# A change to a kernel

A Trainium2 kernel in raw Bass. Each change is traced through the code before it is run; then its result is given, and at the end why.

## The inputs

From the reference program:

~~~python
D_MODEL = 1024
BATCH = 1
SEQ = 256
DEPTH = 1
DA_HEADS = 8
DA_HEAD_DIM = 64
DA_V_DIM = 2 * DA_HEAD_DIM
DA_QK_W = DA_HEADS * 2 * DA_HEAD_DIM
DA_V_W = DA_HEADS * DA_V_DIM
Q_BLOCK = 128
DIL_PAIRS = ((128, 1), (512, 4), (2048, 16))
DIL_HEADS_PER_GROUP = 4
DIL_HEADS = DIL_HEADS_PER_GROUP * len(DIL_PAIRS)
DIL_HEAD_DIM = 64
DIL_W = DIL_HEADS * DIL_HEAD_DIM
DIL_OUT_W = DIL_HEADS_PER_GROUP * DIL_HEAD_DIM
N_BRANCH = 2
IN_COLS = 2 * DA_QK_W + DA_V_W + 3 * DIL_W + N_BRANCH * D_MODEL
ROPE_THETA = 500000.0
ROT_DIM = 16
D_FF = 2816
EPS = 1e-6
NEG = -1e30
N_META = 16
D_HY = 512
HY_GROUPS = 8
HY_SHORT = 3
HY_EMB = 33
HY_BANDS = (HY_EMB - 1) // 2
HY_FFN = 64
HY_TARGET = 1e-2
HY_DECAY_HI = 0.3
HY_DECAY_LO = 1.5
D_RG = 1024
RG_HEADS = 8
RG_HEAD_DIM = D_RG // RG_HEADS
RG_CONV = 4
RG_C = 8.0
PEER_HEADS = 8
N_KEYS = 128
N_EXPERTS = N_KEYS * N_KEYS
D_KEY = 256
D_HALF = D_KEY // 2
PEER_TOPK = 16
PEER_CHUNK = 16
D_IN = 3 * D_HY + 2 * D_RG + 2 * D_MODEL
def setup_inputs(seed=0):
    out = dict(first_inputs(seed))
    for name, value in second_inputs(seed + 1).items():
        if name != "x":
            out[name + "_2"] = value
    return out
def setup_inputs(seed=0):
    import zlib
    import numpy as np
    out = dict(_drawn_inputs(seed))
    spreads = {}
    factors = {'g_final_2': 8.287,
     'g_mix_2': 2.815,
     'b_gate_2': 7.675,
     'hy_conv_b_2': 2.895,
     'hy_b1_2': 2.889,
     'hy_freq_2': 8.0,
     'rg_gate_b_2': 27.47,
     'g_ffn_2': 30.728,
     'rg_conv_b_2': 6.03}
    for name, (base, spread) in spreads.items():
        noise = np.random.default_rng([zlib.crc32(name.encode()), seed]).standard_normal(out[name].shape)
        drawn = base * np.exp(spread * noise) if base else spread * noise
        out[name] = __import__('jax').numpy.asarray(drawn.astype(out[name].dtype))
    for name, factor in factors.items():
        out[name] = (out[name] * factor).astype(out[name].dtype)
    return out
~~~

## The kernel

This version passes the check below. Parts that the changes do not touch are left out, as marked.

~~~python
import math
from contextlib import ExitStack
import numpy as np
import concourse.bass as bass
from concourse import mybir
F32 = mybir.dt.float32
F32R = mybir.dt.float32r
I32 = mybir.dt.int32
U32 = mybir.dt.uint32
BF16 = mybir.dt.bfloat16
ALU = mybir.AluOpType
ACT = mybir.ActivationFunctionType
AX = mybir.AxisListType
P = 128
D = 1024
KT = D // P
T = 256
NM = 16
L = T + NM
FF = 2816
FT = FF // P
EPS = 1e-6
DA_H = 8
DH = 64
DIL = ((1, 64), (4, 64), (16, 64))
DIL_H = 4
# ... lines 27 to 31 left out
HYT = HY // P
# ... lines 33 to 37 left out
NK = 128
NA = 96
N_EARLY = 48
TOPK = 16
ROWS = ((0, 1, 16, 0), (1, 4, 8, 16), (4, 16, 4, 40))
PAIRS = 88
NS = 6
NW = 3
EARLY = 4
CW = 1024
# ... lines 48 to 54 left out
START, N_CHUNKS = {}, 0
for _name, _n in STAGES:
    START[_name] = N_CHUNKS
# ... lines 58 to 60 left out
def _split_plan():
    by, hi, lo, before, slot = [], [], [], [], []
    turn, kind = 0, None
    made = {"hi": 0, "pool": 0, "dve": 0}
    for name, n in STAGES:
        for r in range(n):
# ... lines 67 to 69 left out
                who = None
            elif (name, r) in BY_POOL:
# ... lines 72 to 78 stand in the diff
            elif name == "experts" and r >= 2 * NA and (r == n - 1 or r > 2 * NA and r % 2 == 0):
                who = "dve"
# ... lines 81 to 103 left out
COL, N_COLS = {}, 0
# ... lines 105 to 118 left out
def build(nc, x_d, meta_d, pos_d, stream_d, cols_d, w1_d, w2_d, w3_d, zt_d, decay_d, dft_d, idft_d, mask_d, sq_d, keys_d, out_d):
    with ExitStack() as ctx:
# ... lines 121 to 126 left out
        def sem(name):
            return ctx.enter_context(nc.semaphore(name))
        ring = sb("ring", [P, NS, CW])
# ... lines 130 to 139 left out
        small = sb("small", [P, 256])
# ... lines 141 to 146 left out
        ring_lo = over("ring_lo", "ring", 0, [P, NS, CW])
# ... lines 148 to 157 left out
        class Space:
            def __init__(self, base, at=0):
                self.base, self.at = base, at
            def take(self, *shape):
                n = int(np.prod(shape))
                piece = self.base[:, self.at:self.at + n]
                self.at += n
                assert self.at <= self.base.shape[1], (self.at, self.base.shape)
                if len(shape) == 2:
                    piece = piece.rearrange("p (a b) -> p a b", a=shape[0])
                if len(shape) == 3:
                    piece = piece.rearrange("p (a b c) -> p a b c", a=shape[0], b=shape[1])
                return piece
        def col(name, n=0):
            at = COL[name] + n
# ... lines 173 to 177 left out
        FW_T = P + NM
        dft, dft_end = s.take(2, 2, FW_T), s.take(FW_T)
        idft, idft_other, idft_end = s.take(2, T), s.take(2, P), s.take(T)
# ... lines 181 to 186 left out
        iota = s.take(NK)
        place_hot, row_weight = [pair_of(s.take(128)), pair_of(swap)], [pair_of(s.take(64)), pair_of(small[:, 0:64])]
        io16 = s.take(TOPK)
# ... lines 190 to 199 left out
        arg, turn, hdn = s.take(L), s.take(L), s.take(L)
# ... lines 201 to 208 left out
        first = s.at
# ... lines 210 to 227 left out
        eps_half, eps_full, spare = small[:, 240:241], small[:, 241:242], small[:, 242:243]
# ... lines 229 to 265 left out
        spots = s.take(4, 2, PH * TOPK)
        spot_b = s.take(2, 2, PH * TOPK // 2).bitcast(BF16)
        key_b = s.take(2, 2 * PH * TOPK // 2).bitcast(BF16)
        assert s.at <= TOP_AT + 42 * NK
        gates_all = arena[:, :].rearrange("p (e t) -> p e t", t=T)
        x_tok = arena[:, 0:2 * D].rearrange("p (a d) -> p a d", a=2)
        sum_t = small[:, 198:204].rearrange("p (a b) -> p a b", a=2)
        sq_out = sq.rearrange("p k l -> p (k l)")[:, 0:4 * 512].rearrange("p (a d) -> p a d", a=4)
        sums_of = small[:, 192:198].rearrange("p (a b) -> p a b", a=2)
# ... lines 275 to 280 stand in the diff
        h_hi, h_lo = sem("h_hi"), sem("h_lo")
        oa_hi, oa_lo, merged_hi, merged_lo = sem("oa_hi"), sem("oa_lo"), sem("merged_hi"), sem("merged_lo")
        gg_hi, gg_lo, merged2_hi, merged2_lo = sem("gg_hi"), sem("gg_lo"), sem("merged2_hi"), sem("merged2_lo")
# ... lines 284 to 290 stand in the diff
        ssq_ready, std_ready = sem("ssq_ready"), sem("std_ready")
        rstd_ready, rstd_spread = sem("rstd_ready"), sem("rstd_spread")
        sub_rstd, sub_spread = sem("sub_rstd"), sem("sub_spread")
        early_hi, early_lo, early_scaled = sem("early_hi"), sem("early_lo"), sem("early_scaled")
# ... lines 295 to 301 stand in the diff
        lam_prod, lam_sum, lam_exp = sem("lam_prod"), sem("lam_sum"), sem("lam_exp")
# ... lines 303 to 317 left out
        conv_out, hy_ready = sem("conv_out"), sem("hy_ready")
        rg_gated, rg_tanh, rg_den, rg_sqrt, rg_ready, decay_ready = (
            sem("rg_gated"), sem("rg_tanh"), sem("rg_den"), sem("rg_sqrt"), sem("rg_ready"), sem("decay_ready"))
        merged2_ready = sem("merged2_ready")
        lam_e, sp_ready, rg_rate = sem("lam_e"), sem("sp_ready"), sem("rg_rate")
        pq_copied, sc_out, sc_copied = sem("pq_copied"), sem("sc_out"), sem("sc_copied")
        cv_ready, ce_ready, ew_ready, ew_turned, ewt_ready = (
            sem("cv_ready"), sem("ce_ready"), sem("ew_ready"), sem("ew_turned"), sem("ewt_ready"))
# ... lines 326 to 332 stand in the diff
        N_SMALL, N_CONST = 5, 18
        def acc(n):
            return ps[:, n // 2, (n % 2) * T:(n % 2 + 1) * T]
        def token_tiles(w):
            return ((P, slice(0, 2)), (NM, slice(2, 3)))[:1 if w == T else 2]
# ... lines 338 to 347 left out
        def hi_part(c):
            if c >= START["experts"]:
                return peer_hi[:, SLOT[c], :]
            if SLOT[c] >= 2 * NW:
                return low_hi[:, SLOT[c] - 2 * NW, :]
            return main_hi[:, SLOT[c], :] if SLOT[c] < NW else more_hi[:, SLOT[c] - NW, :]
# ... lines 354 to 403 left out
        def _(sp):
            def part(n):
                sp.dma_start(x[:, 2 * n:2 * n + 2, NM:L], x_d[:, 2 * n:2 * n + 2, :]).then_inc(loaded_part[n], 16)
# ... lines 407 to 417 stand in the diff
                chunk(c)
            sp.dma_start(posi.bitcast(I32), pos_d).then_inc(loaded_pos, 16)
            whole = (N_CHUNKS - NS) // NS
            with sp.Fori(0, whole) as i:
                for m in range(NS):
                    sp.wait_ge(chunk_done, i * NS + (m + 1))
                    sp.dma_start(ring[:, m, :], stream_d[bass.ds(i * NS + (NS + m), 1), :, :].rearrange("a p n -> p (a n)")).then_inc(landed[m], 16)
            for c in range(NS + whole * NS, N_CHUNKS):
                sp.wait_ge(chunk_done, c - NS + 1)
                sp.dma_start(ring[:, c % NS, :], stream_d[c]).then_inc(landed[c % NS], 16)
            for t in range(2):
                for b, made in enumerate((out_act, out_dve)):
                    sp.wait_ge(made, 4 * (t + 1))
                    sp.dma_start(out_d[:, 4 * b:4 * b + 4, t * P:(t + 1) * P], h[:, 4 * b:4 * b + 4, NM + t * P:NM + (t + 1) * P]).then_inc(stored, 16)
            sp.wait_ge(stored, 16 * 4)
        @block.gpsimd
        def _(pool):
            def lo(c, i=0, his=0, los=0):
                if LO[c] > 1:
                    pool.wait_ge(lo_pool, later(LO[c] - 1, i, los))
                pool.wait_ge(hi_ready, later(HI[c], i, his))
                nc.gpsimd.tensor_tensor(ring_lo[:, c % NS, :], ring[:, c % NS, :], hi_part(c).bitcast(F32), ALU.subtract).then_inc(lo_pool, 1)
            def run(c, n):
                with pool.Fori(0, n // NS) as i:
                    for m in range(NS):
                        lo(c + m, i, NS, NS)
# ... lines 444 to 467 stand in the diff
            run(START["qk"] + 4, START["gates"] - START["qk"] - 4)
            run(START["gates"], START["proj_b"] - START["gates"])
            run(START["proj_a"], START["ffn2"] - START["proj_a"])
            ffn(START["ffn2"], 0)
# ... lines 472 to 475 left out
            for n, c in enumerate(OWN_CHUNKS):
                pool.wait_ge(landed[c % NS], 16 * (c // NS + 1))
                if BEFORE[c] is not None:
                    pool.wait_ge(chunk_done, BEFORE[c] + 1)
                nc.gpsimd.tensor_copy(hi_part(c), ring[:, c % NS, :]).then_inc(own_hi, 1)
                pool.wait_ge(own_hi, n + 1)
                pool.wait_ge(lo_pool, LO[c] - 1)
                nc.gpsimd.tensor_tensor(ring_lo[:, c % NS, :], ring[:, c % NS, :], hi_part(c).bitcast(F32), ALU.subtract).then_inc(lo_pool, 1)
# ... lines 484 to 486 left out
                lo(START["gl"] + n)
# ... lines 488 to 497 stand in the diff
                for m in (0, 2, 4):
# ... lines 499 to 505 left out
        def _(act_e):
            steps = [0]
            def link(ins):
                steps[0] += 1
                ins.then_inc(act_step, 1)
# ... lines 511 to 516 stand in the diff
                act_e.wait_ge(ssq_ready, sums_before(n) + 1)
                for p, c in token_tiles(w):
                    ins = A(root_t[0:p, c], ps[0:p, 6, c], ACT.Sqrt, scale=(4.0 if half else 1.0) / D, bias=(eps_half if half else eps_full)[0:p, :])
                ins.then_inc(std_ready, 1)
            def sqrt_table():
                A(spare, eps_full, ACT.Sqrt)
            def scaled_hi(n, k, name):
                A(h_parts[0][:, k, NM:L], real(x, k), ACT.Copy, scale=col(name, k)).then_inc(h_hi, 1)
                squared_in(n, k, real(x, k))
            def token_roots(f, base):
                def summed(n, src, into):
                    A(squares_tok[:, n, :], src, ACT.Square, accum_out=into).then_inc(tok_summed, 1)
                    if n:
                        act_e.wait_ge(tok_summed, 3 * f + n + 1)
                        act_e.wait_ge(part_ready, 2 * f + n)
                        A(root_t[:, n - 1:n], into, ACT.Sqrt, scale=4.0 / D, bias=sums_of[:, n - 1, 2:3]).then_inc(tok_std, 1)
# ... lines 533 to 538 left out
                A(y_tok[:, 1, 512:1024], by_token(1, 1), ACT.Copy, scale=rstd_t[:, 1:2]).then_inc(y_scaled_act, 1)
            def hi(c, i=0, step=0):
                act_e.wait_ge(landed[c % NS], later(16 * (c // NS + 1), i, step // NS * 16))
                if BEFORE[c] is not None:
                    act_e.wait_ge(chunk_done, later(BEFORE[c] + 1, i, step))
                A(hi_part(c), ring[:, c % NS, :], ACT.Copy).then_inc(hi_ready, 1)
            todo = [0]
            def hi_to(c):
                for n in range(todo[0], c + 1):
                    if BY[n] and n not in OWN_CHUNKS:
                        hi(n)
                todo[0] = c + 1
            def input_hi(ready, w=T):
                for k in range(KT):
# ... lines 553 to 570 stand in the diff
            A(spare, eps_full, ACT.Silu)
            hi_to(5)
            def ffn(f, base):
                def one(n, buf):
                    act_e.wait_ge(scaled, n)
# ... lines 576 to 585 left out
                if f == 0:
                    act_e.dma_start(x[:, :, 0:NM], meta_d).then_inc(loaded_small, 16)
# ... lines 588 to 591 left out
                    for m in range(2, 12):
# ... lines 593 to 596 left out
                        elif m == 4:
                            act_e.dma_start(decay[0:NM, 2, :, :], decay_d[0:NM, 2, :, :]).then_inc(loaded_const, 16)
                            act_e.dma_start(idft, idft_d[:, 0, :, :]).then_inc(loaded_const, 16)
                        elif m in (6, 8):
                            odd = m // 2 - 3
                            for a in range(2):
# ... lines 603 to 609 stand in the diff
                            act_e.dma_start(dft_end[2 * NM * d:2 * NM * d + NM, P:FW_T], dft_d[0:NM, 2, d, P:FW_T]).then_inc(loaded_const, 16)
                            act_e.dma_start(idft_end[2 * NM * d:2 * NM * d + NM, :], idft_d[0:NM, 1, d, :]).then_inc(loaded_const, 16)
                        elif m == 5:
# ... lines 613 to 615 left out
                        elif m in (7, 11):
                            act_e.wait_ge(flt_arg, m // 4)
                            A(hdn[0:FW, :], arg[0:FW, :], ACT.Sin).then_inc(flt_sin, 1)
# ... lines 619 to 627 left out
            token_roots(0, START["ffn1"])
            hi_to(START["qk"] + 3)
# ... lines 630 to 632 left out
            hi_to(START["qk"] + 4)
            root(2, T)
            hi_to(START["qk"] + 5)
            def between(n):
                if n == 0:
                    act_e.wait_ge(lam_sum, 1)
                    A(small[:, 4:6], ps[:, 1, 0:2], ACT.Exp).then_inc(lam_exp, 1)
                    act_e.wait_ge(lam_e, 1)
                    A(small[:, 16:32], small[:, 32:48], ACT.Exp, scale=-1.0).then_inc(lam_exp, 1)
            for n in range(28):
                hi_to(START["qk"] + n + 5)
                between(n)
            hi_to(START["vd"] + 4)
            act_e.wait_ge(chunk_done, START["vd"])
            act_e.wait_ge(r_kept, 2)
            for b in range(4):
                A(va[:, b // 2, (b % 2) * 512:(b % 2 + 1) * 512], ps[:, b, :], ACT.Copy, scale=rstd_t[:, b // 2:b // 2 + 1]).then_inc(va_copied, 1)
            hi_to(START["gates"] + 2)
            act_e.wait_ge(chunk_done, START["gates"])
            for b in range(4):
                c0, cn = (b % 2) * 512, (512, 256)[b % 2]
                A(vd[:, b // 2, c0:c0 + cn], ps[:, 4 + b, 0:cn], ACT.Copy, scale=rstd_t[:, b // 2:b // 2 + 1]).then_inc(vd_copied, 1)
            def da_exps(hd):
# ... lines 656 to 658 left out
                for c in range(2):
                    for q in range(2):
                        A(da_p[:, hd % 2, 2 * c + q, :], ps[:, 2 * (hd % 2) + c, q * T:(q + 1) * T], ACT.Exp,
                          bias=small[:, 48 + 8 * (hd % 2) + 2 * c + q:49 + 8 * (hd % 2) + 2 * c + q],
                          accum_out=small[:, 80 + 8 * (hd % 2) + 2 * c + q:81 + 8 * (hd % 2) + 2 * c + q]).then_inc(da_exp, 1)
            da_exps(0)
            for hd in range(DA_H):
# ... lines 666 to 671 left out
                A(da_at[:, hd % 2, :], ps[:, 6, :], ACT.Copy).then_inc(da_tcopied, 1)
            def dl_exps(j):
                act_e.wait_ge(dl_nbias, 2 * (j + 1))
                o = 98 + 10 * (j % 2)
                for q in range(2):
                    A(dl_p[j % 2][:, :, q, :], dl_p[j % 2][:, :, q, :], ACT.Exp, bias=small[:, o + q:o + 1 + q],
                      accum_out=small[:, o + 6 + q:o + 7 + q]).then_inc(dl_exp, 1)
# ... lines 679 to 750 left out
            for n in range(12):
                part = (2, 1, 0)[n // 4] * HYT + n % 4
# ... lines 753 to 846 left out
            def beside(e):
                at = 4 * joins(e)
# ... lines 849 to 873 left out
            def tokens_out(t):
                act_e.wait_ge(xt_turned, t + 1)
                for b in range(2):
                    A(x_tok[:, t, b * 512:(b + 1) * 512], ps[:, 6 + b, :], ACT.Copy).then_inc(xt_ready, 1)
# ... lines 878 to 890 left out
            def out_of(t):
                for j in range(4):
                    if j == 0:
                        act_e.wait_ge(tok_turned, 2 * t + 1)
                    A(h[:, j, NM + t * P:NM + (t + 1) * P], turned_back(t, 0, j), ACT.Copy, scale=col(NORMS[8], j)).then_inc(out_act, 1)
            def scaled_token(t, b):
                act_e.wait_ge(tok_rstd, 4 + t + 1)
                piece = x_tok[:, t, b * 512:(b + 1) * 512]
                A(piece, piece, ACT.Copy, scale=rstd_t[:, t:t + 1]).then_inc(tok_scaled_act, 1)
            for n, (t, b) in enumerate(((0, 0), (0, 1), (1, 1))):
                act_e.wait_ge(xt_added, (1, 2, 4)[n])
# ... lines 902 to 908 stand in the diff
            out_of(1)
        @block.vector
        def _(dve):
# ... lines 912 to 936 left out
            def keep_rstd(n):
                inverse_root(n, T)
                V.tensor_copy(rstd_out[:, 0:T], rstd(T)).then_inc(r_kept, 1)
                dve.wait_ge(r_kept, n // 2 + 1)
# ... lines 941 to 960 left out
            def residual_by_token(f, base, name):
# ... lines 962 to 969 left out
                V.tensor_scalar(sums_of[:, 1, 2:3], sums_of[:, 1, 0:1], 4.0 / D, 4.0 * EPS, ALU.mult, ALU.add).then_inc(part_ready, 1)
                def scale(t, b):
                    piece = y_tok[:, t, b * 512:(b + 1) * 512]
                    V.tensor_scalar(piece, piece, rstd_t[:, t:t + 1], None, ALU.mult).then_inc(y_scaled, 1)
# ... lines 974 to 981 left out
            def early_low(seen, k, parts, src, name):
                dve.wait_ge(early_hi, seen + k + 1)
                V.scalar_tensor_tensor(parts[1][:, k, :], src, col(name, k), parts[0][:, k, :].bitcast(F32), ALU.mult, ALU.subtract).then_inc(early_lo, 1)
            def scaled_lo(use, k, name):
                dve.wait_ge(h_hi, use * KT + k + 1)
                V.scalar_tensor_tensor(h_parts[1][:, k, NM:L], real(x, k), col(name, k), h_parts[0][:, k, NM:L].bitcast(F32), ALU.mult, ALU.subtract).then_inc(h_lo, 1)
# ... lines 988 to 995 left out
            def input_lo(use, w=T):
                for k in range(KT):
                    dve.wait_ge(h_hi, use * KT + k + 1)
                    V.tensor_tensor(h_parts[1][:, k, L - w:L], h[:, k, L - w:L], h_parts[0][:, k, L - w:L].bitcast(F32), ALU.subtract).then_inc(h_lo, 1)
            def lo(c, i=0, his=0, los=0):
                dve.wait_ge(hi_ready, later(HI[c], i, his))
                V.tensor_tensor(ring_lo[:, c % NS, :], ring[:, c % NS, :], hi_part(c).bitcast(F32), ALU.subtract).then_inc(lo_dve, 1)
            def low_part(parts, whole, n):
# ... lines 1004 to 1016 stand in the diff
                    dve.wait_ge(loaded_pos, 16)
# ... lines 1018 to 1020 left out
                elif piece == 1:
# ... lines 1022 to 1026 left out
            lam = cols[:, COL["rg_lambda_2"]:COL["rg_lambda_2"] + 16]
            def filter_angle(layer, piece):
                if piece == 0:
                    dve.wait_ge(flt_pe, layer + 1)
                    b, at = COL[("hy_b1_2", "hy_b2_2")[layer]], COL["hy_freq_2"] + layer
# ... lines 1032 to 1035 left out
            def ffn(f, base):
                def one(n, done, buf):
                    dve.wait_ge(chunk_done, done)
                    both = ps[:, 4 + buf, :].rearrange("p (a t) -> p a t", a=2)
                    up = ps[:, 4 + buf, T:2 * T]
                    V.tensor_tensor(both, both, rstd_out[:, 0:T].unsqueeze(1).to_broadcast([P, 2, T]), ALU.mult).then_inc(scaled, 1)
                    dve.wait_ge(silu_ready, n)
                    V.tensor_tensor(up, silu[:, buf, :], up, ALU.mult).then_inc(act_gated, 1)
                    dve.wait_ge(act_gated, n)
                    V.tensor_copy(ffn_act[0][:, buf, :], up).then_inc(act_hi, 1)
                    dve.wait_ge(act_hi, n)
                    V.tensor_tensor(ffn_act[1][:, buf, :], up, ffn_act[0][:, buf, :].bitcast(F32), ALU.subtract).then_inc(act_ready, 1)
                def turn_of(m, i=0, step=0):
                    lo(base + 3 * m + 1, i, 3 * step, step)
                    one(i * 2 + (f * FT + m + 1) if step else f * FT + m + 1, i * 6 + (base + 3 * m + 1) if step else base + 3 * m + 1, m % 2)
                one(f * FT + 1, base + 2, 0)
                one(f * FT + 2, base + 4, 1)
                plain = 2
                if f == 0:
                    for n in (1, 2):
                        V.tensor_tensor(small[:, n - 1:n], col(f"lambda_q{n}"), col(f"lambda_k{n}"), ALU.mult).then_inc(lam_prod, 1)
                    V.scalar_tensor_tensor(small[:, 32:48], lam, -1.0, lam, ALU.mult, ALU.max).then_inc(lam_e, 1)
                    for m in range(2, 12):
                        lo(base + 3 * m + 1)
                        if m < 5:
                            rope_angles(m - 2)
                        elif m in (5, 6):
                            filter_angle(0, m - 5)
                        elif m in (9, 10):
                            filter_angle(1, m - 9)
                        one(m + 1, base + 3 * m + 1, m % 2)
                    plain = 12
                with dve.Fori(0, (FT - plain) // 2) as i:
                    for m in (plain, plain + 1):
                        turn_of(m, i, 2)
# ... lines 1071 to 1271 left out
            for n in range(12):
                dve.wait_ge(hy_tap, n + 1)
                src = in2_bank(RT + n)
                part = (2, 1, 0)[n // 4] * HYT + n % 4
# ... lines 1276 to 1431 left out
            for t in range(2):
                link(V.tensor_copy(tif[:, t, :, :], tiu[:, t, :, :]))
                pair = tv[:, t, :, :].rearrange("p (h c) k -> p h c k", c=2)
                for i0, i1, js, at in ROWS:
                    ins = V.tensor_tensor(cand[:, t, :, at:at + (i1 - i0) * js].rearrange("p h (i j) -> p h i j", j=js),
# ... lines 1437 to 1439 left out
                for n in range(PH):
# ... lines 1441 to 1447 stand in the diff
            link(V.tensor_scalar(cijb[:, 0, :, :], flat, 3, None, ALU.logical_shift_right))
# ... lines 1449 to 1476 left out
            V.tensor_tensor(wts, wts, small[:, 208:224].unsqueeze(2).to_broadcast([P, 2 * PH, TOPK]), ALU.mult).then_inc(ew_ready, 1)
# ... lines 1478 to 1502 left out
            def late(e):
                at = 4 * joins(e)
# ... lines 1505 to 1560 left out
            def expert(tile, n, buf, part):
# ... lines 1562 to 1564 left out
                V.tensor_copy(peer_part[0][:, part, :], act_p[:, buf, :]).then_inc(act_hi, 1)
                dve.wait_ge(act_hi, n + 2 * FT)
                V.tensor_tensor(peer_part[1][:, part, :], act_p[:, buf, :], peer_part[0][:, part, :].bitcast(F32), ALU.subtract).then_inc(peer_act, 1)
# ... lines 1568 to 1577 left out
            for e in range(NK - 6, NK):
                lo(base + expert_v(e - 1))
                if e == NK - 1:
                    lo(base + 2 * NK - 1)
                dve.wait_ge(chunk_done, base + expert_v(e - 2) + 1)
                expert(gates_all[:, e, :], e + 1, e % 2, e % 3)
            def add_token(t, b):
# ... lines 1585 to 1591 stand in the diff
                dve.wait_ge(tok_rstd, 4 + t + 1)
            def scaled_token(t, b):
                piece = x_tok[:, t, b * 512:(b + 1) * 512]
                V.tensor_scalar(piece, piece, rstd_t[:, t:t + 1], None, ALU.mult).then_inc(tok_scaled, 1)
            dve.wait_ge(xt_ready, 4)
            dve.wait_ge(y_done, 7)
            add_token(0, 0)
            dve.wait_ge(y_done, 8)
# ... lines 1600 to 1602 left out
            dve.wait_ge(y_done, 9)
            add_token(1, 0)
            token_rstd(0)
# ... lines 1606 to 1613 stand in the diff
            scaled_token(1, 0)
            def out_of(t):
                dve.wait_ge(tok_turned, 2 * t + 2)
                for j in range(4):
                    V.tensor_scalar(h[:, 4 + j, NM + t * P:NM + (t + 1) * P], turned_back(t, 1, j), col(NORMS[8], 4 + j), None, ALU.mult).then_inc(out_dve, 1)
# ... lines 1619 to 1621 left out
        def _(pe):
            M = nc.tensor.matmul
            def land(c):
                pe.wait_ge(landed[c % NS], 16 * (c // NS + 1))
# ... lines 1626 to 1630 left out
            def low(c, i=0, step=0):
                pe.wait_ge(lo_pool if BY[c] == "pool" else lo_dve, later(LO[c], i, step))
# ... lines 1633 to 1670 left out
            def warm_up(n, bank=6):
                for _ in range(n):
                    M(ps[:, bank, T:T + P], ident, ident, start=True, stop=True)
            def opening(first, outs, begins, parts, hi_sem, lo_sem, seen, n=None, late=(0, 0, 0, 0), w=T, sum_at=None, spread_at=None, spread_low=KT - 1):
# ... lines 1675 to 1691 left out
                for pair in range(0, len(outs), 2):
                    for k in range(KT):
                        pe.wait_ge(lo_sem, seen + k + 1)
                        for m in (pair, pair + 1):
                            ins = M(outs[m], hi_part(first + m)[:, k * P:(k + 1) * P], parts(k)[1], start=False, stop=(k == KT - 1), skip_group_check=True)
# ... lines 1697 to 1701 left out
            for _ in range(13):
                M(ps[:, 7, 0:T], warm[:, 0:P], warm, start=True, stop=True)
# ... lines 1704 to 1722 stand in the diff
                    half(j, buf, 1, i, step)
                def second(j, buf, begin, end, i=0, step=0):
                    c = ffn_down(base, j)
                    low(c, i, step)
                    for t in range(2):
                        a_hi, a_lo = (part[:, buf, t * P:(t + 1) * P] for part in ffn_act)
                        for b in range(2):
                            w_hi, w_lo = (part[:, b * 512:(b + 1) * 512] for part in (hi_part(c), ring_lo[:, c % NS, :]))
                            M(by_token(t, b), a_hi, w_hi, start=begin, stop=False)
                            M(by_token(t, b), a_hi, w_lo, start=False, stop=False)
                            ins = M(by_token(t, b), a_lo, w_hi, start=False, stop=end)
                            if end and t + b < 2:
                                ins.then_inc(y_done, 1)
                    ins.then_inc(chunk_done, 1)
                def turn(m, i=0, step=0):
                    pe.wait_ge(act_ready, i * 2 + (f * FT + m - 1) if step else f * FT + m - 1)
                    first(m, m % 2, i, 2 * step)
                    pe.wait_ge(act_ready, i * 2 + (f * FT + m) if step else f * FT + m)
                    second(m - 1, (m - 1) % 2, False, False, i, step)
# ... lines 1742 to 1749 stand in the diff
                second(0, 0, True, False)
                plain = 2
                if f == 0:
# ... lines 1753 to 1755 left out
                    pe.wait_ge(r_kept, 1)
# ... lines 1757 to 1760 left out
                    M(ps[0:FW, 7, 0:L], w2[0:FW, :], hdn[0:FW, :], start=True, stop=True).then_inc(flt_pe, 1)
# ... lines 1762 to 1775 left out
                            ins.then_inc(y_turned, 1)
            ffn(0, START["ffn1"])
# ... lines 1778 to 1784 stand in the diff
                    t0, tn = LT[m]
                    if m:
# ... lines 1787 to 1789 left out
                    for d in range(2):
                        where = slice(0, P) if m < 2 else end_rows(d)
                        positions = slice(m, T, 2) if m < 2 else slice(T, L)
                        ins = M(ps[where, 1 + d, :], hdn[0:FW + 1, positions], w3[0:FW + 1, d * HY:(d + 1) * HY], start=True, stop=True)
# ... lines 1794 to 1813 left out
            pe.wait_ge(lam_prod, 2)
            M(ps[:, 1, 0:2], ones, small[:, 0:2], start=True, stop=True).then_inc(lam_sum, 1)
# ... lines 1816 to 1903 left out
            def dl_values(pair):
# ... lines 1905 to 1909 left out
                for n in range(6):
                    for r in range(2):
                        r0, g, kt = DH * r, n // 2, n % 2
                        at = (DIL_H * g + 2 * pair + r) * DH
# ... lines 1914 to 2019 left out
            def conv_back(c):
# ... lines 2021 to 2024 left out
                at = slice(c * P, (c + 1) * P)
# ... lines 2026 to 2092 left out
            def first(e, i=0, step=0):
# ... lines 2094 to 2167 left out
            pe.wait_ge(gelu_ready, NK - 2)
# ... lines 2169 to 2171 left out
            low(base + expert_v(NK - 2))
            pe.wait_ge(peer_act, NK - 1)
            for t, b in ((0, 0), (0, 1), (1, 0)):
                piece_of(NK - 2, t, b)
            low(base + expert_v(NK - 1))
            pe.wait_ge(peer_act, NK)
            piece_of(NK - 1, 0, 0).then_inc(y_done, 1)
            piece_of(NK - 1, 0, 1).then_inc(y_done, 1)
# ... lines 2180 to 2187 stand in the diff
                        ins = nc.tensor.transpose(turned_back(t, b, j), x_tok[:, t, k * P:(k + 1) * P], ident)
                    ins.then_inc(tok_turned, 1)
# ... lines 2190 to 2266 left out
    for dil, half in DIL:
# ... lines 2268 to 2299 left out
~~~

## The check

Each version is built for the chip and then run in the instruction-level simulator with its race detector on. The run must end, and the outputs must be finite and agree with the reference within bounds. A version can fail by a data race, a semaphore race, a deadlock, NaN or inf, wrong values, a read of memory that it has not written, or a refusal by the build. The simulator fills memory that was never written with NaN and refuses most reads of bytes that still belong to an earlier tile. The race detector takes semaphore waits and drains, with what follows from them, as order. Queue order serves between TensorE's matmuls and transposes, except in the row-tile case below; on another engine it does not order a compute instruction's write after an earlier compute instruction's read, whatever the distance. It also counts as data races, when nothing orders them, two engines on one PSUM bank and 32-partition quadrant, reads included; two matmuls from different row tiles of one tiling mode into one bank and quadrant; and two Pool instructions in which different Q7 cores both read or both write the same 16 partitions, the cores being counted from each operand's start partition. A wait on an engine's compute instruction covers its earlier compute instructions. Most reads of SBUF or PSUM bytes last written under another tensor's name are refused, padding included.

## Change 1, to the kernel above

~~~diff
--- before.py
+++ after.py
@@ -72,7 +72,7 @@
                 who = "pool"
             elif name in FIVE:
                 who = "dve"
-            elif name in ("ffn1", "ffn2") and r >= 4 and r % 3 == 1 or name == "ffn1" and r < 2:
+            elif name in ("ffn1", "ffn2") and r >= (7 if name == "ffn1" else 4) and r % 3 == 1 or name == "ffn1" and r < 3:
                 who = "dve"
             elif name == "experts" and (N_EARLY <= r < NA or NA <= r < 2 * NA and r % 2):
                 who = "dve"
@@ -275,6 +275,7 @@
         y_tok = h.rearrange("p k l -> p (k l)")[:, 0:2 * D].rearrange("p (a d) -> p a d", a=2)
         squares_tok = sq.rearrange("p k l -> p (k l)")[:, 0:4 * 512].rearrange("p (a d) -> p a d", a=4)
         landed = [sem(f"landed{i}") for i in range(NS)]
+        half_landed, half_hi, half_lo = sem("half_landed"), sem("half_hi"), sem("half_lo")
         chunk_done = sem("chunk_done")
         hi_ready = sem("hi_ready")
         lo_pool, lo_dve, own_hi = sem("lo_pool"), sem("lo_dve"), sem("own_hi")
@@ -284,7 +285,6 @@
         loaded_mask, loaded_keys = sem("loaded_mask"), sem("loaded_keys")
         loaded_cols, loaded_square, loaded_pos = sem("loaded_cols"), sem("loaded_square"), sem("loaded_pos")
         loaded_small, loaded_const = sem("loaded_small"), sem("loaded_const")
-        iota_ready = sem("iota_ready")
         dve_step = sem("dve_step")
         act_step = sem("act_step")
         sq_ready, sq_added = sem("sq_ready"), sem("sq_added")
@@ -295,7 +295,7 @@
         h_ready, x_ready = sem("h_ready"), sem("x_ready")
         y_kept, y_scaled, y_scaled_act, y_turned = sem("y_kept"), sem("y_scaled"), sem("y_scaled_act"), sem("y_turned")
         half_summed, part_ready = sem("half_summed"), sem("part_ready")
-        y_done, gy_ready, r_kept, scaled, eps_set = sem("y_done"), sem("gy_ready"), sem("r_kept"), sem("scaled"), sem("eps_set")
+        y_done, gy_ready, r_kept, scaled, const_made = sem("y_done"), sem("gy_ready"), sem("r_kept"), sem("scaled"), sem("const_made")
         warm_set = sem("warm_set")
         loaded_part = [sem(f"loaded_part{n}") for n in range(KT // 2)]
         flt_pe, flt_arg, flt_sin, flt_k = sem("flt_pe"), sem("flt_arg"), sem("flt_sin"), sem("flt_k")
@@ -326,7 +326,6 @@
         sel_ready, g_token, g_copied, g_gated, late_gated = sem("sel_ready"), sem("g_token"), sem("g_copied"), sem("g_gated"), sem("late_gated")
         gelu_ready, peer_act = sem("gelu_ready"), sem("peer_act")
         xt_turned, xt_ready, xt_added = sem("xt_turned"), sem("xt_ready"), sem("xt_added")
-        half_out, part_out = sem("half_out"), sem("part_out")
         tok_summed, tok_std, tok_rstd = sem("tok_summed"), sem("tok_std"), sem("tok_rstd")
         tok_scaled, tok_scaled_act, tok_turned, out_act, out_dve = sem("tok_scaled"), sem("tok_scaled_act"), sem("tok_turned"), sem("out_act"), sem("out_dve")
         stored = sem("stored")
@@ -407,11 +406,9 @@
             def chunk(c):
                 sp.dma_start(ring[:, c, :], stream_d[c]).then_inc(landed[c], 16)
             part(0)
-            part(1)
-            chunk(0)
-            part(2)
-            part(3)
-            chunk(1)
+            for c in range(2):
+                sp.dma_start(ring[:, c, 0:CW // 2], stream_d[c, :, 0:CW // 2]).then_inc(half_landed, 16)
+                sp.dma_start(ring[:, c, CW // 2:CW], stream_d[c, :, CW // 2:CW]).then_inc(landed[c], 16)
             chunk(2)
             sp.dma_start(square[:], sq_d).then_inc(loaded_square, 16)
             for c in range(3, NS):
@@ -444,24 +441,24 @@
                 for m in range(n - n % NS, n):
                     lo(c + m)
             def ffn(base, first):
-                for r in range(first, 4):
+                for r in range(first, 5 if first else 4):
                     lo(base + r)
                 with pool.Fori(0, (FT - 2) // 2) as i:
                     for m in (2, 3):
                         lo(base + 3 * m - 1, i, 6, 4)
                         lo(base + 3 * m, i, 6, 4)
                 lo(base + 3 * FT - 1)
-            nc.gpsimd.memset(eps_half, 4.0 * EPS).then_inc(eps_set, 1)
-            pool.wait_ge(eps_set, 1)
-            nc.gpsimd.memset(eps_full, EPS).then_inc(eps_set, 1)
-            pool.wait_ge(eps_set, 2)
-            nc.gpsimd.memset(dft_end, 0.0).then_inc(eps_set, 1)
-            pool.wait_ge(eps_set, 3)
-            nc.gpsimd.memset(idft_end, 0.0).then_inc(eps_set, 1)
-            pool.wait_ge(eps_set, 4)
-            nc.gpsimd.memset(hdn[64:65, :], 1.0).then_inc(iota_ready, 1)
-            pool.wait_ge(iota_ready, 1)
-            ffn(START["ffn1"], 2)
+            nc.gpsimd.memset(eps_half, 4.0 * EPS).then_inc(const_made, 1)
+            pool.wait_ge(const_made, 1)
+            nc.gpsimd.memset(eps_full, EPS).then_inc(const_made, 1)
+            pool.wait_ge(const_made, 2)
+            nc.gpsimd.memset(dft_end, 0.0).then_inc(const_made, 1)
+            pool.wait_ge(const_made, 3)
+            nc.gpsimd.memset(idft_end, 0.0).then_inc(const_made, 1)
+            pool.wait_ge(const_made, 4)
+            nc.gpsimd.memset(hdn[64:65, :], 1.0).then_inc(const_made, 1)
+            pool.wait_ge(const_made, 5)
+            ffn(START["ffn1"], 3)
             for n in range(4):
                 lo(START["qk"] + n)
             pool.wait_ge(h_lo, 2 * KT)
@@ -488,10 +485,10 @@
             run(START["wq"], START["experts"] - START["wq"])
             pool.wait_ge(lo_pool, LO[START["experts"] - 1])
             pool.wait_ge(x_ready, 8 * 4)
-            nc.gpsimd.iota(iota, pattern=[[1, NK]], base=0, channel_multiplier=0, allow_small_or_imprecise_dtypes=True).then_inc(iota_ready, 1)
-            pool.wait_ge(iota_ready, 2)
-            nc.gpsimd.iota(io16, pattern=[[1, TOPK]], base=0, channel_multiplier=0, allow_small_or_imprecise_dtypes=True).then_inc(iota_ready, 1)
-            pool.wait_ge(iota_ready, 3)
+            nc.gpsimd.iota(iota, pattern=[[1, NK]], base=0, channel_multiplier=0, allow_small_or_imprecise_dtypes=True).then_inc(const_made, 1)
+            pool.wait_ge(const_made, 6)
+            nc.gpsimd.iota(io16, pattern=[[1, TOPK]], base=0, channel_multiplier=0, allow_small_or_imprecise_dtypes=True).then_inc(const_made, 1)
+            pool.wait_ge(const_made, 7)
             base = START["experts"]
             run(base, N_EARLY)
             with pool.Fori(0, NA // 6) as i:
@@ -511,6 +508,8 @@
                 act_e.wait_ge(act_step, steps[0])
             A = nc.scalar.activation
             act_e.dma_start(cols[:], cols_d).then_inc(loaded_cols, 16)
+            for n in range(1, KT // 2):
+                act_e.dma_start(x[:, 2 * n:2 * n + 2, NM:L], x_d[:, 2 * n:2 * n + 2, :]).then_inc(loaded_part[n], 16)
             def squared_in(n, k, src, w=T):
                 A(squares_at(n)[:, k, 0:w] if k else running(n, w), src, ACT.Square).then_inc(sq_ready, 1)
             def root(n, w, half=False):
@@ -553,18 +552,24 @@
                     act_e.wait_ge(h_ready, ready + k + 1)
                     A(h_parts[0][:, k, L - w:L], h[:, k, L - w:L], ACT.Copy).then_inc(h_hi, 1)
             act_e.wait_ge(loaded_cols, 16)
-            act_e.wait_ge(eps_set, 2)
+            act_e.wait_ge(const_made, 2)
             sqrt_table()
+            def begin(c, piece):
+                at = slice(piece * CW // 2, (piece + 1) * CW // 2)
+                act_e.wait_ge(*((landed[c], 16) if piece else (half_landed, 16 * (c + 1))))
+                A(hi_part(c)[:, at], ring[:, c, at], ACT.Copy).then_inc(hi_ready if piece else half_hi, 1)
             for k in range(KT):
                 if k % 2 == 0:
                     act_e.wait_ge(loaded_part[k // 2], 16)
                 A(h_parts[0][:, k, NM:L], real(x, k), ACT.Copy, scale=col("g_pre_ffn1", k)).then_inc(h_hi, 1)
-                if k == KT // 2 - 1:
-                    hi_to(0)
-            hi_to(2)
+                if k in (3, 5):
+                    begin(0, k // 5)
+            begin(1, 0)
+            begin(1, 1)
+            todo[0] = 2
             for k in range(KT):
-                if k == KT // 2:
-                    hi_to(3)
+                if k in (2, 4):
+                    hi_to(k // 2 + 1)
                 squared_in(0, k, real(x, k))
             hi_to(4)
             root(0, T)
@@ -603,7 +608,7 @@
                                 act_e.dma_start(dft[64 * a:64 * a + 64, odd, :, :], dft_d[odd:P:2, a, :, 0:FW_T]).then_inc(loaded_const, 16)
                         elif m in (9, 10):
                             d = m - 9
-                            act_e.wait_ge(eps_set, 4)
+                            act_e.wait_ge(const_made, 4)
                             for odd in range(2):
                                 at = 2 * NM * (2 * odd + d)
                                 act_e.dma_start(dft_end[at + odd:at + NM:2, 0:P], dft_d[odd:NM:2, 2, d, 0:P]).then_inc(loaded_const, 16)
@@ -902,7 +907,7 @@
                 A(sq_out[:, n, :], x_tok[:, t, b * 512:(b + 1) * 512], ACT.Square, accum_out=sum_t[:, t, b:b + 1]).then_inc(tok_summed, 1)
                 if n:
                     act_e.wait_ge(tok_summed, 6 + n + 1)
-                    act_e.wait_ge(part_out, t + 1)
+                    act_e.wait_ge(part_ready, 4 + t + 1)
                     A(root_t[:, t:t + 1], sum_t[:, t, 1:2], ACT.Sqrt, scale=1.0 / D, bias=sum_t[:, t, 2:3]).then_inc(tok_std, 1)
                     scaled_token(t, n - 1)
             out_of(0)
@@ -1004,13 +1009,18 @@
                 return V.tensor_tensor(parts[:, 1, n, :], whole[:, n, :], parts[:, 0, n, :].bitcast(F32), ALU.subtract)
             V.memset(warm, 1.0).then_inc(warm_set, 1)
             dve.wait_ge(loaded_cols, 16)
+            def begin(c, piece):
+                at = slice(piece * CW // 2, (piece + 1) * CW // 2)
+                dve.wait_ge(*((hi_ready, c + 1) if piece else (half_hi, c + 1)))
+                V.tensor_tensor(ring_lo[:, c, at], ring[:, c, at], hi_part(c)[:, at].bitcast(F32), ALU.subtract).then_inc(lo_dve if piece else half_lo, 1)
             for k in range(KT):
                 scaled_lo(0, k, "g_pre_ffn1")
-                if k == KT // 2 - 1:
-                    lo(0)
-            lo(1)
+                if k in (3, 5):
+                    begin(0, k // 5)
+            begin(1, 0)
+            begin(1, 1)
+            lo(2)
             add_squares(0)
-            lo(4)
             keep_rstd(0)
             def rope_angles(piece):
                 if piece == 0:
@@ -1441,7 +1451,7 @@
                     top16(cv[:, t, n, :], ciu[:, t, n, :], cand[:, t, n, :], scr[:, 0:PAIRS])
                 V.tensor_tensor(ew[:, 2, t, :].rearrange("p (h k) -> p h k", k=TOPK), cv[:, t, :, :],
                                 cv[:, t, :, 0:1].to_broadcast([P, PH, TOPK]), ALU.subtract).then_inc(cv_ready, 1)
-            dve.wait_ge(iota_ready, 3)
+            dve.wait_ge(const_made, 7)
             cijb = cij.bitcast(U32)
             flat = ciu.rearrange("p t h k -> p t (h k)")
             link(V.tensor_copy(every.rearrange("p i k h -> p i (k h)"), io16.unsqueeze(2).to_broadcast([P, TOPK, PH * TOPK])))
@@ -1585,7 +1595,7 @@
                 piece = x_tok[:, t, b * 512:(b + 1) * 512]
                 V.tensor_tensor(piece, piece, by_token(t, b), ALU.add).then_inc(xt_added, 1)
             def part_of(t, b):
-                V.tensor_scalar(sum_t[:, t, 2:3], sum_t[:, t, b:b + 1], 1.0 / D, EPS, ALU.mult, ALU.add).then_inc(part_out, 1)
+                V.tensor_scalar(sum_t[:, t, 2:3], sum_t[:, t, b:b + 1], 1.0 / D, EPS, ALU.mult, ALU.add).then_inc(part_ready, 1)
             def token_rstd(t):
                 dve.wait_ge(tok_std, 4 + t + 1)
                 V.reciprocal(rstd_t[:, t:t + 1], root_t[:, t:t + 1]).then_inc(tok_rstd, 1)
@@ -1606,8 +1616,8 @@
             dve.wait_ge(chunk_done, N_CHUNKS)
             add_token(1, 1)
             dve.wait_ge(xt_added, 3)
-            V.scalar_tensor_tensor(sq_out[:, 3, :], x_tok[:, 1, 0:512], 1.0, x_tok[:, 1, 0:512], ALU.mult, ALU.mult, accum_out=sum_t[:, 1, 0:1]).then_inc(half_out, 1)
-            dve.wait_ge(half_out, 1)
+            V.scalar_tensor_tensor(sq_out[:, 3, :], x_tok[:, 1, 0:512], 1.0, x_tok[:, 1, 0:512], ALU.mult, ALU.mult, accum_out=sum_t[:, 1, 0:1]).then_inc(half_summed, 1)
+            dve.wait_ge(half_summed, 3)
             part_of(1, 0)
             scaled_token(0, 1)
             token_rstd(1)
@@ -1704,19 +1714,24 @@
             def ffn(f, base):
                 def half(j, buf, part, i=0, step=0, beside=None):
                     c = ffn_up(base, j) - 1 + part
-                    low(c, i, step)
+                    if j:
+                        low(c, i, step)
                     for k in range(KT):
                         if j == 0 and part == 0:
                             pe.wait_ge(h_lo, k + 1)
+                        if j == 0 and k == 0:
+                            pe.wait_ge(half_lo, c + 1)
+                        elif j == 0 and k == KT // 2:
+                            low(c)
                         ins = product(ps[:, 4 + buf, part * T:(part + 1) * T], c, k * P, h_real(k), k == 0, k == KT - 1)
                         if beside and k < KT - 1:
                             beside(k)
                     ins.then_inc(chunk_done, 1)
                 def norm_beside(k):
-                    if k == 1:
+                    if k == 0:
                         pe.wait_ge(loaded_square, 16)
                         sum_of(0)
-                    if k == 6:
+                    if k == 4:
                         spread_rstd(0)
                 def first(j, buf, i=0, step=0):
                     half(j, buf, 0, i, step)
@@ -1742,8 +1757,8 @@
                 if f == 0:
                     half(0, 0, 0)
                     half(0, 0, 1)
-                    half(1, 1, 0, beside=norm_beside)
-                    half(1, 1, 1)
+                    half(1, 1, 0)
+                    half(1, 1, 1, beside=norm_beside)
                 else:
                     opening(base, [ps[:, 4 + m // 2, m % 2 * T:(m % 2 + 1) * T] for m in range(4)], (True, False, True, False), h_real, h_hi, h_lo, 2 * KT, 4, spread_low=KT // 2)
                 pe.wait_ge(act_ready, f * FT + 1)
@@ -1778,7 +1793,7 @@
             turn_back(0)
             def between(n):
                 if n == 8:
-                    pe.wait_ge(iota_ready, 1)
+                    pe.wait_ge(const_made, 5)
                     pe.wait_ge(qk_ready, 6)
                 if n in (8, 11, 14):
                     m = (n - 8) // 3
@@ -2180,8 +2195,11 @@
             piece_of(NK - 2, 1, 1).then_inc(chunk_done, 1)
             piece_of(NK - 1, 1, 0).then_inc(y_done, 1)
             piece_of(NK - 1, 1, 1).then_inc(chunk_done, 1)
+            warm_up(8, 7)
             for t in range(2):
                 for b in range(2):
+                    if t and not b:
+                        warm_up(5, 7)
                     pe.wait_ge(*((tok_scaled_act, t + 1) if b == t else (tok_scaled, t + 1)))
                     for j in range(4):
                         k = 4 * b + j
~~~

### Trace

1. The diff, hunk by hunk.
- `_split_plan`: ffn1 chunks r<3 and r>=7 with r%3==1 go to "dve", so chunk 2 moves to DVE and chunk 4 leaves it.
- Semaphores: `half_landed`, `half_hi`, `half_lo` and `const_made` are added. `iota_ready`, `eps_set`, `half_out` and `part_out` are removed.
- SP: only `part(0)` stays. Chunks 0 and 1 load as two 512-column halves each.
- Pool: `ffn` covers 3..4 for ffn1, and its memsets and iotas count on `const_made`.
- ACT: it issues x parts 1 to 3, gets a half-wise `begin`, moves `hi_to`, and waits on `const_made` and `part_ready`.
- DVE: half-wise `begin`, `lo(2)` in place of `lo(4)`, and renamed waits and increments.
- PE: `half` waits on `half_lo`, `norm_beside` moves to chunk 3, and warm-up matmuls go into bank 7 at the end.

2. Does the split agree with the engines that do the work? DVE makes chunks 0, 1 and 2, giving `lo_dve` 1, 2, 3. Pool runs `range(3, 5)`, so chunks 3 and 4. Its loop then takes 3m-1 and 3m: 5, 6, 8, 9 on the first trip, 11, 12, 14, 15 on the next, 59, 60, 62, 63 on the last, then 65. DVE's `lo(base + 3 * m + 1)` starts at 7. Nothing is missed or doubled. ffn2 has first=0, so `range(0, 4)` and chunk 4 on DVE stay as they were.

3. The `hi_ready` order: `begin(0,1)` gives 1, `begin(1,1)` gives 2, `todo[0] = 2` makes `hi_to(2)` do chunk 2 only (3), then chunks 3 and 4 give 4 and 5. DVE's `begin(c,1)` waits `hi_ready` at c+1, which agrees, and `half_hi` counts 1 and 2 in step with `begin(c,0)`. All of these come from ACT alone, in its order.

4. The new loads. SP issues in the loop, for c=0: `ring[:, 0, 0:CW // 2]` with `.then_inc(half_landed, 16)`, then the second half on `landed[0]`. For c=1 it issues `ring[:, 1, 0:CW // 2]` with the same `.then_inc(half_landed, 16)`, then `landed[1]`. No SP wait stands between these four. Two DMAs can therefore be in flight on `half_landed`, 32 in total.

5. Who waits on it? ACT in `begin(0,0)`: `act_e.wait_ge(half_landed, 16 * (c + 1))`, i.e. 16 with c=0. Then it reads `ring[:, 0, 0:512]`. Could queue order on SP save it? The Trainium skill's DMA page says completion is not FIFO per issuing engine. It adds that two in-flight DMAs sharing one semaphore can satisfy the wait for the first with the second's engine completions. Example: 12 engines finish the first half of chunk 0 and 4 early ones finish that of chunk 1. The sum is 16 while four engines' shares of chunk 0 are stale.

6. Does another wait close it? Before `begin(0,0)` ACT has waited on `loaded_cols`, `const_made` 2, and `loaded_part[0]` and `[1]`. These are other transfers and, for `const_made`, memsets, and part 0 being issued ahead on SP orders nothing for the chunk halves. `landed[0]` is waited on only in `begin(0,1)`, after the read. The wait at 16 can thus be met by either transfer's increments. The later wait at 32 is the full total and is sound. By contrast the other in-flight loads, `landed[i]` and `loaded_part[n]`, have one semaphore per slot.

7. PE's halves. `half(0,0,0)` has c=0: `half_lo` 1 at k=0 covers weight columns 0..511 for k=0..3, and at k=4 `low(0)` asks `lo_dve` 1. For c=1 the values are 2 and 2. DVE wrote `ring_lo` in the same halves, after ACT's matching half of `hi_part`. The column ranges match.

8. Could moving the norm to `half(1, 1, 1)` deadlock? PE needs chunk 3's low part, from Pool at `hi_ready` 4, which ACT gives at k=4 of its squares. `sum_of(0)` at k=0 follows DVE's `add_squares(0)`, which needs only `lo(2)` and ACT's squares. `spread_rstd(0)` at k=4 needs ACT's root, behind `hi_to(4)`, whose chunk SP loads with no wait. DVE's `keep_rstd(0)` then proceeds. The chain has no cycle.

9. x parts 1 to 3 from ACT's queue keep one semaphore each, and ACT waits per pair of k. DVE reads x only behind `h_hi`. These are ordered.

10. `const_made`: Pool waits on each value before the next increment; 1..5 are memsets, 6 and 7 are the iotas. ACT's 2 and 4, PE's 5 and DVE's 7 name the same events as before.

11. Merged counts. `part_ready` takes two increments per residual, so 4 before the end, and ACT's `4 + t + 1` asks 5 and 6. `half_summed` at 3 presumes one per residual; those lines are left out. Both final increments printed are on DVE.

12. End warm-ups: `M(ps[:, bank, T:T + P], ident, ident, ...)` with bank 7. The earlier ACT reader of bank 7 is `tokens_out`. Its place relative to the last gelu, and the banks of `turned_back`, are in lines left out, so no finding rests here.

13. Weighing. The plan counts, halves, norm move and renamed semaphores hold on the printed lines. The shared `half_landed` does not: two unordered DMA completions feed the wait at 16. It stands at the first weight read, ahead of any doubt about bank 7. The same hole leaves ACT's read of `ring[:, 0, 0:512]` unordered with its DMA, but the root is a wait that different increments can meet. The forecast is a semaphore race on `half_landed`.

Verdict before the run: it fails with a semaphore race (chance of passing: 10 in 100).

### Result

The version failed with a semaphore race.

~~~text
SemaphoreRace: Activation (I-804) waits for semaphore $106 half_landed >= 16, which can be met by SP (I-67) (incremented it to 16) and also by SP (I-69) (incremented it to 32): on hardware the wait may pass after either.
~~~

## Trying a fix

Step 5 found this: the Activation wait `half_landed` >= 16 is the one in `begin(0, 0)`, and SP's increments to 16 (I-67) and 32 (I-69) are the first halves of chunks 0 and 1. They need separate semaphores; `stored`, idle until the end, can take the second.

~~~diff
--- before.py
+++ after.py
@@ -408,5 +408,5 @@
             part(0)
             for c in range(2):
-                sp.dma_start(ring[:, c, 0:CW // 2], stream_d[c, :, 0:CW // 2]).then_inc(half_landed, 16)
+                sp.dma_start(ring[:, c, 0:CW // 2], stream_d[c, :, 0:CW // 2]).then_inc((half_landed, stored)[c], 16)
                 sp.dma_start(ring[:, c, CW // 2:CW], stream_d[c, :, CW // 2:CW]).then_inc(landed[c], 16)
             chunk(2)
@@ -427,5 +427,5 @@
                     sp.wait_ge(made, 4 * (t + 1))
                     sp.dma_start(out_d[:, 4 * b:4 * b + 4, t * P:(t + 1) * P], h[:, 4 * b:4 * b + 4, NM + t * P:NM + (t + 1) * P]).then_inc(stored, 16)
-            sp.wait_ge(stored, 16 * 4)
+            sp.wait_ge(stored, 16 * 5)
         @block.gpsimd
         def _(pool):
@@ -557,5 +557,5 @@
             def begin(c, piece):
                 at = slice(piece * CW // 2, (piece + 1) * CW // 2)
-                act_e.wait_ge(*((landed[c], 16) if piece else (half_landed, 16 * (c + 1))))
+                act_e.wait_ge((half_landed, stored)[c] if piece == 0 else landed[c], 16)
                 A(hi_part(c)[:, at], ring[:, c, at], ACT.Copy).then_inc(hi_ready if piece else half_hi, 1)
             for k in range(KT):
~~~

`half_landed` now has one increment. On `stored`, chunk 1's half brings 16, and the four output stores come after `out_act`, which ACT raises long after its wait, so they cannot meet it. The last wait asks for the full total of 80. No semaphore is added. The risk is a left-out use of `stored`, or a fault that the first one hid in the merged `half_summed` count or the warm-up in bank 7. Chance of passing: 80 in 100.

The patched version passed the check.

The run confirms that one increment on `half_landed` and a final wait for 80 on `stored` pass the check; it was not run on a chip. The patch cures the fault and gives up no part of the change and no overlap. `stored` now serves a load and the output stores, so its last wait must count both. The feared faults in `half_summed` and bank 7 did not appear, though no run tested those hunks alone.

## Why change 1 failed

The rule that decides the case is in the Trainium skill's DMA page: two DMAs in flight on one semaphore can together fill a wait meant for the first. Before the change, chunks 0 and 1 each loaded whole on their own `landed[c]`. A chip would be exposed too: ACT could copy stale columns of `ring[:, 0, 0:512]` into `hi_part(0)`. The page reports such stale reads on trn2; for this kernel it is not run.

The trace in hindsight. The forecast was right. Step 5 decided it, with step 6 excluding other waits. The patched version keeps the moved norm, the `const_made` counts, the `half_summed` wait at 3 and the warm-ups in bank 7 (steps 8, 10, 11 and 12), and it passed with them, though no run tested any of them alone. Step 8 leaned on `add_squares(0)` and `sum_of(0)`, and steps 11 and 12 on lines left out; the last two said so.

To carry over. When two DMAs count on one semaphore, whether or not they are pieces of one load, check whether both can be in flight at a wait that asks for less than their full sum. The later one is safe for that wait if waits order its issue after that wait, or after the increments that the wait counts.
